# A change to a kernel

A Trainium2 kernel in raw Bass. Each change is traced through the code before it is run; then its result is given, and at the end why.

## The inputs

From the reference program:

~~~python
D_MODEL = 1024
BATCH = 1
SEQ = 2048
DEPTH = 1
DEC_BATCH = 8
DEC_SEQ = 1
PAST_LEN = 16384
PAGE_SIZE = 128
D_MIX = D_MODEL
W_A = D_MIX // 2
W_B = D_MIX - W_A
CHUNK = 128
H_A = 4
P_A = W_A // H_A
GROUP_B = 16
G_B = W_B // GROUP_B
N_STATE = 64
D_IN = 2 * W_A + W_B
N_EXPERTS = 16
N_EXPERT_GROUPS = 4
EXPERTS_PER_GROUP = N_EXPERTS // N_EXPERT_GROUPS
TOP_K = 2
D_FF_EXPERT = D_MODEL // 4
DEEPNORM_ALPHA = (2 * DEPTH) ** 0.25
DEEPNORM_BETA = (8 * DEPTH) ** -0.25
LN_EPS = 1e-5
DT_MIN = 1e-3
DT_MAX = 1e-1
kernel_name = "hymba_gmlp_s5_sharedrouter_moe_step"
~~~

The reference program's inputs, by name, type and shape:

~~~text
x_prompt: float32 [1, 2048, 1024]
x_sample: float32 [8, 1, 1024]
state_ssm_re: float32 [1, 8, 32, 64]
state_ssm_im: float32 [1, 8, 32, 64]
w_in: float32 [1, 1024, 1536]
w_out: float32 [1, 1024, 1024]
ln_v_g: float32 [1, 512]
ln_v_b: float32 [1, 512]
w_s: float32 [1, 4, 128, 128]
b_s: float32 [1, 4, 128]
ssm_a_re: float32 [1, 32, 64]
ssm_a_im: float32 [1, 32, 64]
ssm_log_dt: float32 [1, 32]
ssm_b_re: float32 [1, 32, 64, 16]
ssm_b_im: float32 [1, 32, 64, 16]
ssm_c_re: float32 [1, 32, 16, 64]
ssm_c_im: float32 [1, 32, 16, 64]
ssm_d: float32 [1, 32, 16]
w_glu: float32 [1, 32, 16, 16]
b_glu: float32 [1, 32, 16]
ln1_g: float32 [1, 1024]
ln1_b: float32 [1, 1024]
ln2_g: float32 [1, 1024]
ln2_b: float32 [1, 1024]
w_router: float32 [1024, 16]
router_bias: float32 [16]
w_gate: float32 [1, 16, 1024, 256]
w_up: float32 [1, 16, 1024, 256]
w_down: float32 [1, 16, 256, 1024]
~~~

## The kernel

This version passes the check below. Parts that the changes do not touch are left out, as marked.

~~~python
from contextlib import ExitStack, contextmanager
import concourse.bass as bass
from concourse import mybir
P = 128
F32 = mybir.dt.float32
I32 = mybir.dt.int32
F32R = mybir.dt.float32r
HIGH = -4096
PARTS = ((0, 0), (0, 1), (1, 0))
U32 = mybir.dt.uint32
ACT = mybir.ActivationFunctionType
ALU = mybir.AluOpType
AX = mybir.AxisListType.X
D = 1024
KD = D // P
SEQ = 2048
NS = 8
WA = 512
FT = WA // P
HA = 4
G, Q, N = 32, 16, 64
PAIRS = G // 2
L = 16
# ... lines 24 to 28 left out
CH = SEQ // P
E = 16
EG = 4
FF = 256
# ... lines 33 to 35 left out
ROUND = 12582912.0
PI_IN = 3.1415925
class Place:
    END = 229344
    def __init__(self, nc, at):
        self.nc, self.at = nc, at
    def __call__(self, name, shape, dt=F32):
        size = 4
        for n in shape[1:]:
            size *= n
        assert self.at + size <= self.END, f"{name} ends at {self.at + size}"
        tensor = self.nc.alloc_sbuf_tensor_at(name, shape, dt, offset=self.at)
        self.at += -(-size // 32) * 32
        return tensor
class Chain:
    def __init__(self, engine, sem):
        self.engine, self.sem, self.n, self.base = engine, sem, 0, None
    def value(self):
        return self.n if self.base is None else self.base + self.n
    def __call__(self, instruction):
        instruction.then_inc(self.sem, 1)
        self.n += 1
        self.engine.wait_ge(self.sem, self.value())
    def mark(self, instruction):
        instruction.then_inc(self.sem, 1)
        self.n += 1
    def settle(self):
        self.engine.wait_ge(self.sem, self.value())
    def enter(self, i, per):
        self.before, self.per = self.n, per
        self.base, self.n = i * per + self.before, 0
    def leave(self, times):
        assert self.n == self.per, f"{self.n} steps an iteration, not {self.per}"
        self.base, self.n = None, self.before + times * self.per
def hybrid_step(nc, a, o):
    ctx = ExitStack()
    with ctx, nc.allow_non_contiguous_dma(reason="small parameters are laid out by state"):
        KB = 1024
        keep = Place(nc, 17408)
        def sb(name, shape, dt=F32, where=keep):
            return where(name, shape, dt)
        held = []
        def phase_sem(name):
            held.append(nc.alloc_semaphore(name))
            return held[-1]
        def sems(names):
            return [phase_sem(n) for n in names.split()]
# ... lines 83 to 89 left out
        def dram(name, shape, dt=F32):
            return nc.dram_tensor(name, shape, dt).ap()
        u_dram = dram("u_blocks", [WA, L, K])
        us_dram = dram("u_sample", [NS, WA])
        sq_dram = dram("sq_mats", [PAIRS, P, 2, 4 * P])
        k_dram = dram("k_lags", [(L + HALF - 1) * Q, WA])
# ... lines 96 to 102 stand in the diff
        acc_dram = dram("acc_rows", [SEQ + NS + 2 * P, D])
        ident = sb("ident", [P, P])
# ... lines 105 to 108 left out
        early_at = keep.at
# ... lines 110 to 112 left out
        cb_at = keep.at
# ... lines 114 to 124 left out
        base = keep.at
# ... lines 126 to 155 left out
        with phase() as ph:
# ... lines 157 to 205 left out
            def _(sp):
# ... lines 207 to 287 left out
            def _(gp):
                gp.memset(ident[:], 0.0).then_inc(id_zero, 1)
                gp.wait_ge(id_zero, 1)
                gp.affine_select(out=ident[:], in_=ident[:], compare_op=ALU.not_equal, fill=1.0, base=0,
                                 pattern=[[-1, P]], channel_multiplier=1).then_inc(id_ready, 1)
# ... lines 293 to 304 left out
                gp.affine_select(out=d_row[:], in_=d_row[:], compare_op=ALU.is_equal, fill=0.0, base=Q - P,
                                 pattern=[[0, G], [-1, Q]], channel_multiplier=1).then_inc(d_masked, 1)
# ... lines 307 to 311 left out
                def q_pair(pair, b):
                    sh = [P, L, Q]
# ... lines 314 to 340 left out
            def _(act):
# ... lines 342 to 413 left out
                def low(c):
                    i = c // 2
                    for h in range(2):
                        part = (slice(None), i % 2, slice(4 * h, 4 * h + 4), slice(c % 2 * P, (c % 2 + 1) * P))
                        dve.wait_ge(x_hi_set, 2 * c + h + 1)
                        v.tensor_tensor(xt[1][part], tp[h][:, :].rearrange("p (k n) -> p k n", k=4),
                                        xt[0][part].bitcast(F32), ALU.subtract).then_inc(x_lo_set, 1)
# ... lines 421 to 725 left out
        with phase() as ph:
# ... lines 727 to 748 left out
            TB = K // 8
# ... lines 750 to 833 left out
                def root(c, b):
                    gp.wait_ge(var_set, c + 1)
                    gp.tensor_tensor(rs[:, b, 1:2], rs[:, b, 0:1], half_n[:], ALU.pow).then_inc(rstd_set, 1)
# ... lines 837 to 865 left out
            def _(dve):
# ... lines 867 to 903 left out
                STEPS = 4 + K.bit_length() - 1
# ... lines 905 to 923 left out
                def gate_tile(c, b):
# ... lines 925 to 927 left out
                    for h in range(HA):
                        part = v.scalar_tensor_tensor(gt[:, b % 2, h * P:(h + 1) * P], pg[b % 2][:, h, :], g_col[:, h:h + 1],
# ... lines 930 to 1032 left out
        with phase() as ph:
# ... lines 1034 to 1051 left out
            ts = sb("ts", [P, 4, PAIRS, NS], where=ps_)
# ... lines 1053 to 1072 left out
            ptr = [ph.enter_context(nc.psum_tensor(f"p_turn{i}", [P, 4, P], F32)) for i in range(2)]
# ... lines 1074 to 1144 left out
            def _(act):
# ... lines 1146 to 1191 left out
            def _(dve):
# ... lines 1193 to 1247 left out
                def carried():
# ... lines 1249 to 1254 left out
                    sh = [P, PAIRS, NS]
# ... lines 1256 to 1288 left out
            def _(pe):
# ... lines 1290 to 1304 left out
                def outputs(pair, slot, first):
# ... lines 1306 to 1315 left out
                    for r in range(2):
                        for g in range(2):
                            rows = slice(g * N, (g + 1) * N)
# ... lines 1319 to 1349 left out
                def carried_in():
                    pe.wait_ge(h0_in, 32)
                    flat = ptr[1][:, :, :].rearrange("p a b -> p (a b)")
# ... lines 1353 to 1401 left out
        TILES = CH + 1
        BIG = 1e30
        ROWS = SEQ + NS
        NT = (2 * ROWS + E * (P - 1)) // P
        GS = 4
        NT += -NT % GS
        late = Place(nc, base + 153 * KB)
        scores = sb("scores", [P, TILES, E], where=late)
        GU = 2 * KD * FF
# ... lines 1411 to 1424 stand in the diff
            z = sb("z", [P, 2, D], where=pt)
            x1 = sb("x1", [P, 2, D], where=pt)
            ax1 = sb("ax1", [P, 2, D], where=pt)
# ... lines 1428 to 1434 left out
            ag = sb("ag1", [P, 2, 2], where=pt)
            rs = sb("rs1", [P, 2, 2], where=pt)
# ... lines 1437 to 1444 stand in the diff
            SEL = 6
            w4, w16_, rb = (sb(n, [P, k], where=tmp_s) for n, k in (("w4", EG), ("w16r", E), ("rb", E)))
            s_bi, s_m1, s_mid = (sb(n, [P, SEL, E], where=tmp_s) for n in ("s_bi", "s_m1", "s_mid"))
            s_p6 = sb("s_p6", [P, SEL, EG, 6], where=tmp_s)
# ... lines 1449 to 1457 stand in the diff
            ptr = [ph.enter_context(nc.psum_tensor(f"p_x1t{i}", [P, 4, P], F32)) for i in range(2)]
# ... lines 1459 to 1467 stand in the diff
            wd_high, wd_low = sems("d_wd_high d_wd_low")
            FIRST_D = AUNITS + BUNITS + CUNITS + GUNITS
# ... lines 1470 to 1480 left out
            def high_of(t):
                return yb_r[:, t] if t >= 0 else cb_high[:]
# ... lines 1483 to 1488 stand in the diff
                return (y[:, bass.ds(p - 1, 1)].rearrange("p o f n -> p (o f) n") for y in (ya, yb))
            block = ph.enter_context(nc.Block())
            @block.sync
            def _(sp):
# ... lines 1493 to 1495 left out
                for dst, name in ((g1_row, "ln1_g"), (b1_row, "ln1_b")):
                    sp.dma_start(dst[:], bass.AP(tensor=a[name].tensor, offset=0, ap=[[0, P], [1, D]])).then_inc(row_in, 16)
                sp.dma_start(w_r[:, :, 0:E], a["w_router"].rearrange("(k p) e -> p k e", p=P)).then_inc(wr_in, 16)
                def rows_in(p, b):
                    sp.wait_ge(x1_set, p + 1)
                    sp.dma_start(z[:, b, :], a["x_prompt"][0, bass.ds(p * P + P, P), :]).then_inc(z_in[b], 16)
# ... lines 1502 to 1512 stand in the diff
                stores(1, 1)
                for n in range(2):
                    rows = slice(SEQ + NS + n * P, SEQ + NS + n * P + P)
                    sp.dma_start(acc_dram[rows, :], ax1[:, 1, :]).then_inc(ax1_stored[1], 16)
                def units_in(p):
                    sp.wait_ge(mix_low, p * 2 + 2)
# ... lines 1519 to 1528 left out
                for p in range(2, CH + 1):
# ... lines 1530 to 1532 left out
                    if p < CH - 1:
                        rows_in(p, p % 2)
# ... lines 1535 to 1540 stand in the diff
                    sp.wait_ge(s[0], (CH // 2 + 1) * 16)
                sp.wait_ge(x1_stored[1], CH // 2 * 16)
                sp.wait_ge(ax1_stored[1], (CH // 2 + 2) * 16)
            @block.gpsimd
            def _(gp):
                def low(c, b, n=P):
                    for h, src in enumerate(mixer(c)):
                        part = slice(h * FT, (h + 1) * FT)
                        gp.wait_ge(mix_high, c * 2 + h + 1)
                        gp.tensor_tensor(mixt[1][:, b, part, 0:n], src, mixt[0][:, b, part, 0:n].bitcast(F32),
                                         ALU.subtract).then_inc(mix_low, 1)
                def root(c, b, n=P):
                    gp.wait_ge(var_set, c + 1)
                    gp.tensor_tensor(rs[0:n, b, 1:2], rs[0:n, b, 0:1], neg_half[0:n], ALU.pow).then_inc(rstd_set, 1)
# ... lines 1555 to 1563 left out
                gp.wait_ge(sc_zero, 2)
                gp.affine_select(out=live[:], in_=live[:], compare_op=ALU.is_ge, fill=0.0, base=NS - 1,
                                 pattern=[[0, 1]], channel_multiplier=-1).then_inc(sel_set, 1)
                io = dict(allow_small_or_imprecise_dtypes=True)
                gp.dma_start(rb[:], bass.AP(tensor=a["router_bias"].tensor, offset=0, ap=[[0, P], [1, E]])).then_inc(rb_in, 16)
                gp.iota(w4[:], [[-1, EG]], base=EG, channel_multiplier=0, **io).then_inc(sel_set, 1)
                gp.iota(w16_[:], [[-1, E]], base=E, channel_multiplier=0, **io).then_inc(sel_set, 1)
# ... lines 1571 to 1577 stand in the diff
                root(0, 0, NS)
# ... lines 1579 to 1610 stand in the diff
                    if not first:
                        act.wait_ge(o_prod, c - 1)
                    for h, src in enumerate(mixer(c)):
                        nc.scalar.copy(mixt[0][:, b, h * FT:(h + 1) * FT, 0:n], src).then_inc(mix_high, 1)
# ... lines 1615 to 1673 left out
            def _(dve):
                v = nc.vector
                ch = Chain(dve, ddch)
                def select(lo, n, have, sample=False, rows=P):
                    dve.wait_ge(r_set, have)
                    tt, ts, stt, rd = v.tensor_tensor, v.tensor_scalar, v.scalar_tensor_tensor, v.tensor_reduce
# ... lines 1680 to 1683 left out
                    bi, m1, mid = s_bi[0:rows, 0:n], s_m1[0:rows, 0:n], s_mid[0:rows, 0:n]
                    p6, gs, gq = s_p6[0:rows, 0:n], s_gs[0:rows, 0:n], s_gq[0:rows, 0:n]
                    red, s1, s2 = s_red[0:rows, 0:n], s_s1[0:rows, 0:n], s_s2[0:rows, 0:n]
# ... lines 1687 to 1694 left out
                    def first_max(x, weight, mid, out, k):
                        sh = [rows, n, k]
# ... lines 1697 to 1715 left out
                    if sample:
                        ch.settle()
                        for one in (oh1, oh2):
# ... lines 1719 to 1724 stand in the diff
                    for m in range(2):
                        cols = slice(m * SUP, (m + 1) * SUP)
                        v.scalar_tensor_tensor(z[0:n, b, cols], z[0:n, b, cols], ALPHA, po[b][m][0:n, :], ALU.mult,
                                               ALU.add).then_inc(z_set, 1)
                def norm(c, b, first, half, n=P):
                    dve.wait_ge(z_set, c * 2 + 2)
# ... lines 1731 to 1752 left out
                def units(p):
# ... lines 1754 to 1756 left out
                    for u, t in STEPS_D[p]:
                        v.tensor_tensor(low_of(t), raw_of(t), high_of(t).bitcast(F32), ALU.subtract).then_inc(wd_low, 1)
                dve.wait_ge(row_in, 32)
                residual(0, 0, 0, NS)
                norm(0, 0, True, 0, NS)
                residual(1, 1, 0)
# ... lines 1763 to 1777 stand in the diff
                norm(CH, 0, False, CH // 2)
                turn(CH, 0)
                select(CH + 1 - SEL, SEL, CH + 1, True)
            @block.tensor
            def _(pe):
# ... lines 1783 to 1850 left out
                pe.wait_ge(z_set, CH * 2)
# ... lines 1852 to 1855 left out
                gather_parts(CH, False)
        with phase() as ph:
# ... lines 1858 to 1878 stand in the diff
            spare, nothing = sb("spare_e", [P, 1], where=late), sb("nothing", [P, 1], where=late)
            gi, si = sb("gi", [P, GS], U32, where=late), sb("si", [P, 2], U32, where=late)
            pt = Place(nc, base)
            xh, xl = sb("xg_high", [P, 2, KD, P], F32R, where=pt), sb("xg_low", [P, 2, KD, P], F32R, where=pt)
            yo = sb("yo", [P, 2, D], where=pt)
            sl = sb("sl", [P, 2, FF], where=pt)
            hh = sb("hh", [P, 2, FF], where=pt)
# ... lines 1886 to 1894 stand in the diff
            st2, ag2 = sb("st2", [P, TILES, 2, 6], where=rows), sb("ag2", [P, TILES, 2], where=rows)
            var2, rstd2 = sb("var2", [P, TILES], where=rows), sb("rstd2", [P, TILES], where=rows)
# ... lines 1897 to 1899 left out
            rows = Place(nc, ya_at)
# ... lines 1901 to 1907 left out
            zi_at = base + 53 * KB + 2 * GU * 4
# ... lines 1909 to 1911 left out
            zi_early = sb("zi_early", [P, EARLY, D], where=Place(nc, early_at))
            rows = Place(nc, zi_at)
# ... lines 1914 to 1920 stand in the diff
            pt_xx = ph.enter_context(nc.psum_tensor("p_xt", [P, 2, 4, P], F32))
# ... lines 1922 to 1935 stand in the diff
            added = [phase_sem(f"added{i}") for i in range(2)]
            BY_ACT = 9
# ... lines 1938 to 1956 left out
            def _(sp):
# ... lines 1958 to 1966 left out
                def raw_landed(e):
                    sp.wait_ge(gu_in[e % 2], (e // 2 + 1) * 32)
                    sp.sem_inc(raw_ready, 1)
# ... lines 1970 to 1975 stand in the diff
                    down(e)
                for e in range(2):
# ... lines 1978 to 1997 left out
                sp.wait_ge(te_set, 3)
                real = [sp.value_load(tab_r[0:1, n:n + 1], min_val=16, max_val=NT * 8) for n in range(2)]
                for n in range(2):
                    sp.wait_ge(added[n], real[n])
# ... lines 2002 to 2007 stand in the diff
                for n, c in enumerate(ORDER):
                    if KINDS[n] in "PQ":
                        sp.wait_ge(lifted, 2 * lifts(n))
# ... lines 2011 to 2016 left out
                sp.wait_ge(y_stored, TILES * 16)
            @block.gpsimd
            def _(gp):
                gp.memset(nothing[:], 0.0).then_inc(nothing_set, 1)
                gp.wait_ge(nothing_set, 1)
                def gather(i, b, first):
# ... lines 2023 to 2028 stand in the diff
                    gp.indirect_dma_start(xg[:, b, :], None, x1_dram,
                                          bass.IndirectOffsetOnAxis(ap=gi[:, b:b + 1], axis=0)).then_inc(xg_in[b], 16)
                def add(i, b, first):
                    if first:
                        gp.wait_ge(lists_set, 2)
                    else:
                        gp.wait_ge(added[b], (i - b) * 8)
                    gp.tensor_copy(si[:, b:b + 1], s_idx[:, bass.ds(i, 1)]).then_inc(si_set, 1)
                    gp.wait_ge(si_set, i + 1)
                    gp.wait_ge(yo_act, i + 1)
                    gp.wait_ge(yo_dve, i + 1)
# ... lines 2040 to 2053 stand in the diff
                for b in range(GS):
                    gather(GS + b, b, False)
                    add(b, b % 2, b < 2)
# ... lines 2057 to 2091 left out
            @block.vector
            def _(dve):
                v = nc.vector
# ... lines 2095 to 2141 stand in the diff
                ch(ts(tix[:], tix_row, float(E - 1), None, ALU.min))
                ch(ts(tab[0:1, 1, :], tix[:], 1.0, None, ALU.add))
# ... lines 2144 to 2152 stand in the diff
                for n in range(2):
                    ch(ts(tab_r[:, n:n + 1], te[:, E - 1:E], 1.0 - n, None, ALU.add))
                ch(ts(tab_r[:], tab_r[:], 1, None, ALU.logical_shift_right))
                ch(ts(tab_r[:], tab_r[:], 4, None, ALU.logical_shift_left))
                v.memset(var2[:], 1.0).then_inc(te_set, 1)
                def turn(i, b):
                    for h in range(2):
                        part = slice(h * 4, h * 4 + 4)
                        dve.wait_ge(xt_hi, i * 2 + h + 1)
                        low = tt(xl[:, b, part, :], pt_x[h], xh[:, b, part, :].bitcast(F32), ALU.subtract)
                    low.then_inc(xt_lo, 1)
                def prep(i, slot, cs):
                    for c in cs:
                        at = slice(c * QG, (c + 1) * QG)
                        dve.wait_ge(hi_set, i * 4 + 4 + c + 1)
                        low = tt(wgu[:, slot, 1, at], raw[:, slot, at], wgu[:, slot, 0, at].bitcast(F32), ALU.subtract)
                        low.then_inc(prep_done if c == 3 else low_set, 1)
                def hidden(i, b, first):
# ... lines 2171 to 2177 stand in the diff
                    tt(ht[1][:, b], pt_h[:, :, :], ht[0][:, b].bitcast(F32), ALU.subtract).then_inc(ht_set, 1)
                def result(i, b, first):
# ... lines 2180 to 2182 left out
                    v.tensor_copy(yo[:, b, SUP:D], pd[1][:, :]).then_inc(yo_dve, 1)
                def step(i, b, begun=2, last=False):
# ... lines 2185 to 2243 left out
            def _(act):
# ... lines 2245 to 2273 left out
                def step(i, b, begun=2, last=False):
# ... lines 2275 to 2292 left out
                def result(i, b, first):
                    act.wait_ge(d_prod, i + 2)
                    if not first:
                        act.wait_ge(added[b], (i - b) * 8)
# ... lines 2297 to 2308 stand in the diff
                for i in range(4):
                    step(i, i % 2, i // 2)
# ... lines 2311 to 2359 left out
            @block.tensor
            def _(pe):
# ... lines 2362 to 2388 stand in the diff
                        pe.wait_ge(xt_lo, i)
                    for k in range(KD):
# ... lines 2391 to 2429 left out
                def step(i, g, start=False, last=False):
# ... lines 2431 to 2478 left out
~~~

## The check

Each version is built for the chip and then run in the instruction-level simulator with its race detector on. The run must end, and the outputs must be finite and agree with the reference within bounds. A version can fail by a data race, a semaphore race, a deadlock, NaN or inf, wrong values, a read of memory that it has not written, or a refusal by the build. The simulator fills memory that was never written with NaN and refuses most reads of bytes that still belong to an earlier tile.

## Change 1, to the kernel above

~~~diff
--- before.py
+++ after.py
@@ -96,7 +96,8 @@
         XH = 2 * P
         NH = SEQ // XH
         xt_dram = [dram(f"x_turned_{n}", [NH, P, KD * XH]) for n in ("high", "low")]
-        x1_dram = dram("x1_rows", [SEQ + NS, D])
+        XW = D + E
+        x1_dram = dram("x1_rows", [SEQ + NS, XW])
         wd_dram = [dram(f"w_down_{n}", [E, P, 4 * SUP]) for n in ("high", "low")]
         wd_src = a["w_down"][0].rearrange("e (p k) (h f) -> e p (k h) f", p=P, h=2)
         NUNITS = 4 * E
@@ -1411,14 +1412,17 @@
         QG = GU // 4
         steady = Place(nc, mixs_at)
         i48, i128 = sb("i48", [P, NT], where=steady), sb("i128", [P, P], where=steady)
-        thr, id1, valid = (sb(n, [P, TILES], where=steady) for n in ("thr", "id1", "valid"))
+        id1, xslot = sb("id1", [P, TILES], where=steady), sb("xslot", [1, NT], where=steady)
         padrow, ones_e = sb("padrow", [P, NT], where=steady), sb("ones_e", [P, E], where=steady)
         below = sb("below", [P, P], F32R, where=steady)
         late_ones = Place(nc, base - P * 4 - 32)
         ones2, less = sb("ones2", [P, P], F32R, where=late_ones), sb("less", [2, 1], where=late_ones)
         assert late_ones.at <= base
-        reset = sb("reset", [P, E, TILES], where=steady)
-        ones_f = sb("ones_f", [P, P], where=steady)
+        CHOICES = {6: (0, 4), 10: (4, 4), 13: (8, 3)}
+        LAST = sum(n for _, n in CHOICES.values())
+        comb = sb("comb", [P, TILES, E], where=steady)
+        cum = sb("cum", [P, LAST + 1, E], F32R, where=steady)
+        ones_f = sb("ones_f", [P, P], where=Place(nc, late.at))
         assert steady.at <= mixs_at + 2 * WA * 4
         with phase() as ph:
             pt = Place(nc, base)
@@ -1437,8 +1441,9 @@
             neg_half = sb("neg_half", [P, 1], where=pt)
             assert pt.at <= base + 153 * KB, pt.at - base
             kept = Place(nc, k_lag_at)
-            oh1, oh2 = (sb(n, [P, TILES, E], where=kept) for n in ("oh1", "oh2"))
-            msk = sb("msk", [P, TILES, E], F32R, where=kept)
+            oh12 = sb("oh12", [P, 2, TILES, E], where=kept)
+            oh1, oh2 = oh12[:, 0], oh12[:, 1]
+            msk = sb("msk", [P, TILES + 1, E], F32R, where=kept)
             gate_k = sb("gate_k", [P, 2, TILES], where=kept)
             assert kept.at <= k_lag_at + 2 * WA * 4
             tmp_s = Place(nc, us_at)
@@ -1449,9 +1454,11 @@
             s_gs, s_gq = sb("s_gs", [P, SEL, EG], where=tmp_s), sb("s_gq", [P, SEL, EG], where=tmp_s)
             s_red, s_s1, s_s2 = (sb(n, [P, SEL], where=tmp_s) for n in ("s_red", "s_s1", "s_s2"))
             live = sb("live", [P, 1], where=tmp_s)
+            part_k = sb("part_k", [P, 2, SEL, E], where=Place(nc, early_at))
+            assert 2 * SEL * E * 4 <= cb_at - early_at
             RG = P // 4
             w_r = sb("w_r", [P, KD, RG], where=tmp_s)
-            late_d = Place(nc, late.at)
+            late_d = Place(nc, late.at + P * 4)
             rq, fold = sb("rq", [P, P], where=late_d), sb("fold", [P, E], where=late_d)
             assert tmp_s.at <= base - P * 4 - 32
             po = [[ph.enter_context(nc.psum_tensor(f"p_out{i}{n}", [P, SUP], F32)) for n in range(2)] for i in range(2)]
@@ -1459,9 +1466,9 @@
             prt = ph.enter_context(nc.psum_tensor("p_router", [P, E], F32))
             prq = ph.enter_context(nc.psum_tensor("p_parts", [P, P], F32))
             (row_in, wr_in, half_set, mix_high, mix_low, o_prod, z_set, var_set, rstd_set, x1_set, ax1_set, x1_turned, x1t_act,
-             x1t_dve, r_prod, r_set, sc_zero, ddch, rb_in, sel_set, consts, wo_high, wo_low, rq_prod, rq_set, fold_set) = sems("""row1_in wr_in half_set mix_high mix_low o_prod z_set var1_set
+             x1t_dve, r_prod, r_set, sc_zero, ddch, rb_in, sel_set, consts, wo_high, wo_low, rq_prod, rq_set, fold_set, chosen, comb_set, dgch) = sems("""row1_in wr_in half_set mix_high mix_low o_prod z_set var1_set
              rstd1_set x1_set ax1_set x1_turned x1t_act x1t_dve r_prod r_set sc_zero ddch
-             rb_in sel_set consts wo_high wo_low rq_prod rq_set fold_set""")
+             rb_in sel_set consts wo_high wo_low rq_prod rq_set fold_set chosen comb_set dgch""")
             z_in = [phase_sem(f"z_in{i}") for i in range(2)]
             x1_stored = [phase_sem(f"x1_stored{i}") for i in range(2)]
             wd_ld, wd_st = ([phase_sem(f"d_wd_{k}{i}") for i in range(2)] for k in ("in", "stored"))
@@ -1483,6 +1490,14 @@
             def landed(p, of, each):
                 return sum(len(u) for q, u in STEPS_D.items() if q <= p and (q - p) % of == 0) * each
             ax1_stored = [phase_sem(f"ax1_stored{i}") for i in range(2)]
+            comb_stored = phase_sem("comb_stored")
+            def combine(gp, ch, lo, n):
+                at = slice(lo, lo + n)
+                for k, one in enumerate((oh1, oh2)):
+                    ch.mark(gp.tensor_tensor(part_k[:, k, 0:n], one[:, at, :], gate_k[:, k, at].unsqueeze(2).broadcast_to([P, n, E]), ALU.mult))
+                ch.settle()
+                by_rank = comb[:, at, :].rearrange("p t (j g) -> p t g j", g=EG)
+                return gp.tensor_tensor(by_rank, *(part_k[:, k, 0:n].rearrange("p t (g j) -> p t g j", g=EG) for k in range(2)), ALU.add)
             def mixer(p):
                 if isinstance(p, int) and p == 0:
                     return mixs_t[:, 0:FT, :], mixs_t[:, FT:KD, :]
@@ -1502,11 +1517,11 @@
                 def stores(p, b):
                     rows = bass.ds(p * P - P, P)
                     sp.wait_ge(x1_set, p + 1)
-                    sp.dma_start(x1_dram[rows, :], x1[:, b, :]).then_inc(x1_stored[b], 16)
+                    sp.dma_start(x1_dram[rows, 0:D], x1[:, b, :]).then_inc(x1_stored[b], 16)
                     sp.wait_ge(ax1_set, p + 1)
                     sp.dma_start(acc_dram[rows, :], ax1[:, b, :]).then_inc(ax1_stored[b], 16)
                 rows_in(0, 0)
-                sp.dma_start(x1_dram[SEQ:, :], x1[0:NS, 0, :]).then_inc(x1_stored[0], 16)
+                sp.dma_start(x1_dram[SEQ:, 0:D], x1[0:NS, 0, :]).then_inc(x1_stored[0], 16)
                 sp.wait_ge(ax1_set, 1)
                 sp.dma_start(acc_dram[SEQ:SEQ + NS, :], ax1[0:NS, 0, :]).then_inc(ax1_stored[0], 16)
                 rows_in(1, 1)
@@ -1535,6 +1550,12 @@
                     stores(p, p % 2)
                     if p - 2 in STEPS_D:
                         units_out(p - 2)
+                    if p - 2 in CHOICES:
+                        lo, n = CHOICES[p - 2]
+                        sp.wait_ge(comb_set, list(CHOICES).index(p - 2) + 1)
+                        sp.dma_start(x1_dram[lo * P:(lo + n) * P, D:].rearrange("(t p) e -> p t e", p=P),
+                                     comb[:, lo:lo + n, :]).then_inc(comb_stored, 16)
+                sp.wait_ge(comb_stored, len(CHOICES) * 16)
                 for b in range(2):
                     sp.wait_ge(wd_st[b], landed(CH + b, 2, 32))
                 for s in (x1_stored, ax1_stored):
@@ -1571,7 +1592,9 @@
                 for part in (oh1, oh2, gate_k):
                     gp.memset(part[:], 0.0).then_inc(sel_set, 1)
                 gp.wait_ge(sel_set, 6)
-                gp.tensor_copy(msk[:], oh1[:]).then_inc(sel_set, 1)
+                gp.tensor_copy(msk[:, 0:TILES], oh1[:]).then_inc(sel_set, 1)
+                gp.tensor_copy(msk[:, TILES:], oh1[:, 0:1]).then_inc(sel_set, 1)
+                gp.tensor_copy(cum[:, 0:1], oh1[:, 0:1]).then_inc(sel_set, 1)
                 gp.memset(neg_half[:], -0.5).then_inc(half_set, 1)
                 gp.wait_ge(half_set, 1)
                 low(2, 0)
@@ -1579,32 +1602,38 @@
                 low(3, 1)
                 root(1, 1)
                 gp.iota(i48[:], [[1, NT]], base=0, channel_multiplier=0, **io).then_inc(consts, 1)
-                gp.iota(i128[:], [[1, P]], base=0, channel_multiplier=0, **io).then_inc(consts, 1)
-                gp.iota(thr[:], [[P, TILES]], base=0, channel_multiplier=0, **io).then_inc(consts, 1)
+                gp.iota(i128[:], [[2, P]], base=1 - P, channel_multiplier=0, **io).then_inc(consts, 1)
                 gp.iota(id1[:], [[P, TILES]], base=1, channel_multiplier=1, **io).then_inc(consts, 1)
                 gp.iota(padrow[:], [[0, NT // 2], [P, 2]], base=ROWS + 1, channel_multiplier=1, **io).then_inc(consts, 1)
-                gp.memset(valid[:], 1.0).then_inc(consts, 1)
+                gp.iota(xslot[:], [[0, NT // GS], [XW, GS]], base=D, channel_multiplier=0, **io).then_inc(consts, 1)
                 gp.memset(ones_f[:], 1.0).then_inc(consts, 1)
                 gp.memset(ones_e[:], 1.0).then_inc(consts, 1)
-                gp.memset(reset[:], 1.0).then_inc(consts, 1)
+                gp.iota(less[:], [[0, 1]], base=0, channel_multiplier=-1, **io).then_inc(consts, 1)
+                gp.wait_ge(consts, 8)
+                gp.tensor_copy(ones2[:], ones_f[:]).then_inc(consts, 1)
                 gp.wait_ge(consts, 9)
-                gp.memset(reset[:, :, 0:1], 0.0).then_inc(consts, 1)
-                gp.affine_select(out=valid[:, CH:CH + 1], in_=valid[:, CH:CH + 1], compare_op=ALU.is_ge, fill=0.0,
-                                 base=NS - 1, pattern=[[0, 1]], channel_multiplier=-1).then_inc(consts, 1)
-                gp.tensor_copy(ones2[:], ones_f[:]).then_inc(consts, 1)
-                gp.iota(less[:], [[0, 1]], base=0, channel_multiplier=-1, **io).then_inc(consts, 1)
-                gp.wait_ge(consts, 13)
                 gp.affine_select(out=ones_f[:], in_=ones_f[:], compare_op=ALU.is_gt, fill=0.0, base=0,
                                  pattern=[[1, P]], channel_multiplier=-1).then_inc(consts, 1)
-                gp.wait_ge(consts, 14)
+                gp.wait_ge(consts, 10)
                 gp.tensor_copy(below[:], ones_f[:]).then_inc(consts, 1)
-                with gp.Fori(1, CH // 2 - 1) as i:
-                    for b in range(2):
-                        low(i * 2 + 2 + b, b)
-                        root(i * 2 + b, b)
+                ch = Chain(gp, dgch)
+                gp.wait_ge(sel_set, 9)
+                def count(step):
+                    lo, n = CHOICES[step]
+                    gp.wait_ge(chosen, list(CHOICES).index(step) + 1)
+                    combine(gp, ch, lo, n).then_inc(comb_set, 1)
+                    for t in range(lo, lo + n):
+                        ch(gp.tensor_tensor(cum[:, t + 1], cum[:, t].bitcast(F32), msk[:, t].bitcast(F32), ALU.add))
+                for p in range(2, CH - 2):
+                    low(p + 2, p % 2)
+                    root(p, p % 2)
+                    if p - 2 in CHOICES:
+                        count(p - 2)
                 low(CH, 0)
-                for p in range(CH - 2, CH + 1):
-                    root(p, p % 2)
+                root(CH - 2, 0)
+                root(CH - 1, 1)
+                count(CH - 3)
+                root(CH, 0)
             @block.scalar
             def _(act):
                 def high(c, b, first=False, n=P):
@@ -1719,6 +1748,7 @@
                             ch.mark(ts(one[:, CH, :], one[:, CH, :], live[:, 0:1], None, ALU.mult))
                         ch(ts(gate_k[:, :, CH], gate_k[:, :, CH], live[:, 0:1], None, ALU.mult))
                     ch(tt(ms, o1, o2, ALU.add))
+                    dve.sem_inc(chosen, 1)
                 def residual(c, b, half, n=P):
                     dve.wait_ge(z_in[b], (half + 1) * 16)
                     dve.wait_ge(o_prod, c + 1)
@@ -1763,15 +1793,16 @@
                 dve.wait_ge(wg_stored, GUNITS * 32)
                 turn(0, 0, True, NS)
                 norm(1, 1, True, 0)
-                CHOICES = {6: (0, 4), 10: (4, 4), 13: (8, 3)}
                 for c in range(2, CH):
                     residual(c, c % 2, c // 2)
                     turn(c - 1, 1 - c % 2, c == 2)
                     norm(c, c % 2, False, c // 2)
                     units(c - 2)
                     if c == 4:
-                        dve.wait_ge(sel_set, 7)
+                        dve.wait_ge(sel_set, 9)
                         dve.wait_ge(rb_in, 16)
+                        dve.wait_ge(consts, 11)
+                        ch(v.tensor_scalar(i128[:], i128[:], 0.5, None, ALU.mult))
                     if c in CHOICES:
                         select(*CHOICES[c], c - 1)
                 residual(CH, 0, CH // 2)
@@ -1858,21 +1889,18 @@
             pt = Place(nc, base)
             def tmp(name, shape, dt=F32):
                 return sb(name, shape, dt, where=pt)
-            m1, pos = tmp("m1", [P, TILES, E]), tmp("pos", [P, TILES, E])
-            tot_e, inc_e = (tmp(n, [P, E, TILES]) for n in ("tot_e", "inc_e"))
-            red = tmp("red", [P, 2, TILES])
-            rowf, tilef = (tmp(n, [P, 2, TILES]) for n in ("rowf", "tilef"))
-            posi, posj = tmp("posi", [P, 2, TILES], I32), tmp("posj", [P, 2, TILES], I32)
+            pos, mine = tmp("pos", [P, TILES, E]), tmp("mine", [P, 2, TILES, E])
+            red, rowf, tilef = (tmp(n, [P, 2, TILES]) for n in ("red", "rowf", "tilef"))
+            first = tmp("first", [P, E])
             nt, te = tmp("nt", [P, E]), tmp("te", [P, E])
             past, of_tile, tix, tsl = tmp("past", [P, E]), tmp("of_tile", [P, 2]), tmp("tix", [1, NT]), tmp("tsl", [1, NT])
             lst, pad = tmp("lst", [P, NT]), tmp("pad", [P, NT])
-            tilehot, hot = tmp("tilehot", [P, 2, TILES, 2, NT]), tmp("hot", [P, 2, TILES, NT])
+            hot = tmp("hot", [P, 2, TILES, NT], F32R)
             assert pt.at <= base + 35 * KB, pt.at - base
-            rowhot = sb("rowhot", [P, 2, TILES, P], where=Place(nc, base + 35 * KB))
-            gates = sb("gates", [P, NT], where=late)
+            rowhot = sb("rowhot", [P, 2, TILES, P], F32R, where=Place(nc, base + 35 * KB))
             g_idx, s_idx = sb("g_idx", [P, NT], U32, where=late), sb("s_idx", [P, NT], U32, where=late)
-            small = Place(nc, base + 51 * KB)
-            tab = sb("tab", [P, 5, NT], I32, where=small)
+            small = Place(nc, base + 51 * KB + 512)
+            tab = sb("tab", [P, 6, NT], I32, where=small)
             tab_r = sb("tab_r", [P, 2], I32, where=small)
             assert small.at <= base + 53 * KB
             tab_e = sb("tab_e", [P, E], I32, where=late)
@@ -1886,9 +1914,9 @@
             ht = [sb(f"ht_{n}", [P, 2, 2, P], F32R, where=pt) for n in ("high", "low")]
             assert pt.at <= base + 32 * KB
             pt = Place(nc, base + 35 * KB)
-            xg = sb("xg", [P, GS, D], where=pt)
-            assert pt.at <= base + 53 * KB
-            assert pt.at <= base + 51 * KB
+            xg = sb("xg", [P, GS, XW], where=pt)
+            xg_all = sb("xg_all", [P, GS * XW], where=Place(nc, base + 35 * KB))
+            assert pt.at <= base + 51 * KB + 512
             rows = Place(nc, base + 35 * KB)
             g2_row, b2_row = sb("g2_row", [P, D], where=rows), sb("b2_row", [P, D], where=rows)
             rows = Place(nc, base + 32 * KB)
@@ -1914,7 +1942,8 @@
             b_high, b_parts = (sb(n, [2, D], F32R, where=rows) for n in ("b_high", "b_parts"))
             diag = sb("diag", [P, 2, P], where=rows)
             assert rows.at <= zi_at + EARLY * D * 4
-            b_both = sb("b_both", [2, D], where=Place(nc, base + 47 * KB))
+            b_both = sb("b_both", [2, D], where=Place(nc, zi_at + 3 * D * 4))
+            assert rows.at <= zi_at + 3 * D * 4
             def row_of(c):
                 return zi_early[0:tokens(c), c, :] if c < EARLY else zi[0:tokens(c), c, :]
             pg = [ph.enter_context(nc.psum_tensor(f"p_gu{i}", [P, 2, FF], F32)) for i in range(2)]
@@ -1922,14 +1951,14 @@
             pt_x = [pt_xx[:, h] for h in range(2)]
             pt_h = ph.enter_context(nc.psum_tensor("p_ht", [P, 2, P], F32))
             pd = [ph.enter_context(nc.psum_tensor(f"p_d{i}", [P, SUP], F32)) for i in range(2)]
-            p_ls = ph.enter_context(nc.psum_tensor("p_list", [P, 2, NT], F32))
+            p_ls = ph.enter_context(nc.psum_tensor("p_list", [P, NT], F32))
             (nothing_set, cnt_prod, tables_set, hot_set, list_prod, lists_set, raw_ready, wd_ready, hi_set, prep_done,
              edch, gi_set, si_set, x_turned, xt_hi, xt_lo, gu_prod, silu_set, h_set, h_turned, ht_set, d_prod, yo_act,
              yo_dve, te_set, row2_in, half_set, var_set, rstd_set, g_set, centred, scaled, shifted, y_stored,
-             tile_set, tile_turned, diag_set, lift_prod, lifted, b_split, mean_set, ssq_set, fdch, spun, ht_high, low_set, id_set, row_set, ids_put, gates_put) = sems("""nothing_set cnt_prod tables_set2 hot_set list_prod
+             tile_set, tile_turned, diag_set, lift_prod, lifted, b_split, mean_set, ssq_set, fdch, spun, ht_high, low_set, row_set, comb_set, comb_in, egch) = sems("""nothing_set cnt_prod tables_set2 hot_set list_prod
              lists_set raw_ready wd_ready w_high_set prep_done edch gi_set si_set xg_turned xg_act xg_dve gu_prod silu_set hh_set h_turned
              ht_set d_prod yo_act yo_dve te_set row2_in half2_set var2_set rstd2_set g_set centred scaled shifted
-             y_stored tile_set tile_turned diag_set lift_prod lifted b_split mean_set ssq_set fdch spun ht_high w_low_set id_set row_set ids_put gates_put""")
+             y_stored tile_set tile_turned diag_set lift_prod lifted b_split mean_set ssq_set fdch spun ht_high w_low_set row_set comb_set2 comb_in egch""")
             acc_in = [phase_sem(f"acc_in{c}") for c in range(TILES)]
             gu_in = [phase_sem(f"gu_in{i}") for i in range(2)]
             wd_in = [phase_sem(f"wd_in{i}") for i in range(2)]
@@ -1970,6 +1999,9 @@
                 def down_landed(e):
                     sp.wait_ge(wd_in[e % 2], (e // 2 + 1) * 32)
                     sp.sem_inc(wd_ready, 1)
+                sp.wait_ge(comb_set, 1)
+                sp.dma_start(x1_dram[LAST * P:SEQ, D:].rearrange("(t p) e -> p t e", p=P), comb[:, LAST:CH, :]).then_inc(comb_in, 16)
+                sp.dma_start(x1_dram[SEQ:, D:], comb[0:NS, CH, :]).then_inc(comb_in, 16)
                 for e in range(2):
                     gate_up(e)
                 for e in range(2):
@@ -2002,6 +2034,7 @@
                 rows_in([c for c in ORDER if c < EARLY or c == CH])
                 sp.wait_ge(prep_done, NT)
                 sp.wait_ge(x_turned, NT)
+                sp.wait_ge(h_set, NT - 2)
                 for dst, name in ((g2_row, "ln2_g"), (b_both, "ln2_b"), (b2_row, "ln2_b")):
                     sp.dma_start(dst[:], bass.AP(tensor=a[name].tensor, offset=0, ap=[[0, dst.shape[0]], [1, D]])).then_inc(row2_in, 16)
                 rows_in([c for c in ORDER if EARLY <= c < CH])
@@ -2023,6 +2056,7 @@
                     if not first:
                         gp.wait_ge(xg_in[b], (i - b) * (16 // GS))
                         gp.wait_ge(x_turned, i - GS + 1)
+                        gp.wait_ge(h_set, i - GS + 1)
                     gp.tensor_copy(gi[:, b:b + 1], g_idx[:, bass.ds(i, 1)]).then_inc(gi_set, 1)
                     gp.wait_ge(gi_set, i + 1)
                     gp.tensor_tensor(spare[:], nothing[:], nothing[:], ALU.add)
@@ -2040,14 +2074,8 @@
                     gp.tensor_tensor(spare[:], nothing[:], nothing[:], ALU.add)
                     gp.indirect_dma_start(acc_dram, bass.IndirectOffsetOnAxis(ap=si[:, b:b + 1], axis=0),
                                           yo[:, b, :], None, compute_op=ALU.add).then_inc(added[b], 16)
-                st_ = [P, TILES, NT]
-                gp.wait_ge(id_set, 1)
-                for k in range(2):
-                    gp.wait_ge(hot_set, k + 1)
-                    gp.tensor_tensor(tilehot[:, k, :, 0, :], hot[:, k], id1[:].unsqueeze(2).broadcast_to(st_), ALU.mult).then_inc(ids_put, 1)
-                rest = [P, TILES - BY_ACT, NT]
-                gp.tensor_tensor(tilehot[:, 1, BY_ACT:, 1, :], hot[:, 1, BY_ACT:], gate_k[:, 1, BY_ACT:].unsqueeze(2).broadcast_to(rest),
-                                 ALU.mult).then_inc(ids_put, 1)
+                combine(gp, Chain(gp, egch), LAST, SEL).then_inc(comb_set, 1)
+                gp.wait_ge(comb_in, 32)
                 gp.wait_ge(lists_set, 1)
                 for b in range(GS):
                     gather(b, b, True)
@@ -2095,47 +2123,37 @@
                 ch = Chain(dve, edch)
                 tt, ts, stt, rd = v.tensor_tensor, v.tensor_scalar, v.scalar_tensor_tensor, v.tensor_reduce
                 dve.wait_ge(cnt_prod, 1)
-                cnt, pre = (pd[n][:, 0:TILES * E].rearrange("p (t g j) -> p t g j", g=EG, j=E // EG) for n in (1, 0))
-                by_rank = "p (j g) t -> p t g j"
-                ch(v.tensor_copy(tot_e[:].rearrange(by_rank, g=EG), cnt))
-                flat = "p e t -> p (e t)"
-                ch(v.tensor_tensor_scan(inc_e[:].rearrange(flat), reset[:].rearrange(flat), tot_e[:].rearrange(flat), 0.0,
-                                        ALU.mult, ALU.add))
-                by_e = [P, E, TILES]
-                ch(tt(reset[:], inc_e[:, :, TILES - 1:TILES].broadcast_to(by_e), thr[:].unsqueeze(1).broadcast_to(by_e), ALU.is_gt))
-                ch(rd(nt[:], reset[:], axis=AX, op=ALU.add))
-                ch(ts(nt[:], nt[:], 1.0, None, ALU.max))
+                pre = pd[0][:, 0:TILES * E].rearrange("p (t e) -> p t e", e=E)
+                cnt = pd[0][:, TILES * E:(TILES + 1) * E].rearrange("p (g j) -> p j g", g=EG)
+                by_rank = "p (j g) -> p j g"
+                HALF_TILE = (P - 1) / 2
+                ch(ts(nt[:].rearrange(by_rank, g=EG), cnt, HALF_TILE, 1.0 / P, ALU.add, ALU.mult))
+                ch(ts(nt[:], nt[:], ROUND, None, ALU.add))
+                ch(ts(nt[:], nt[:], -ROUND, 1.0, ALU.add, ALU.max))
                 ch(v.tensor_tensor_scan(te[:], ones_e[:], nt[:], 0.0, ALU.mult, ALU.add))
-                ts(tab_e[:], te[:], 1.0, None, ALU.add).then_inc(te_set, 1)
-                ch(tt(nt[:], te[:], nt[:], ALU.subtract))
-                ch(tt(inc_e[:], inc_e[:], tot_e[:], ALU.subtract))
-                ch(stt(inc_e[:], nt[:].unsqueeze(2).broadcast_to(by_e), float(P), inc_e[:], ALU.mult, ALU.add))
-                ch(tt(pos[:].rearrange("p t (g j) -> p t g j", g=EG), pre, inc_e[:].rearrange(by_rank, g=EG), ALU.add))
-                for k, oh in enumerate((oh1, oh2)):
-                    ch(tt(m1[:], oh[:], pos[:], ALU.mult))
-                    ch(rd(red[:, k, :], m1[:], axis=AX, op=ALU.add))
-                ch(v.tensor_copy(posi[:], red[:]))
-                ch(ts(posj[:], posi[:], P - 1, None, ALU.bitwise_and))
-                ch(v.tensor_copy(rowf[:], posj[:]))
-                ch(ts(posj[:], posi[:], 7, None, ALU.logical_shift_right))
-                ch(v.tensor_copy(tilef[:], posj[:]))
-                tt(id1[:], id1[:], valid[:], ALU.mult).then_inc(id_set, 1)
-                sh, st_ = [P, TILES, P], [P, TILES, NT]
-                dve.wait_ge(id_set, 1)
+                ch(stt(first[:].rearrange("p (g j) -> p j g", g=EG), te[:].rearrange(by_rank, g=EG), -HALF_TILE / P,
+                       nt[:].rearrange(by_rank, g=EG), ALU.add, ALU.subtract))
+                ch(stt(pos[:], first[:].unsqueeze(1).broadcast_to([P, TILES, E]), float(P), pre, ALU.mult, ALU.add))
+                ch(tt(mine[:], oh12[:], pos[:].unsqueeze(1).broadcast_to([P, 2, TILES, E]), ALU.mult))
+                ch(rd(red[:], mine[:], axis=AX, op=ALU.add))
+                ch(ts(tilef[:], red[:], 1.0 / P, ROUND, ALU.mult, ALU.add))
+                ch(ts(tilef[:], tilef[:], -ROUND, None, ALU.add))
+                ch.mark(stt(rowf[:], tilef[:], -float(P), red[:], ALU.mult, ALU.add))
+                st_ = [P, TILES, NT]
                 for k in range(2):
                     tt(hot[:, k], i48[:].unsqueeze(1).broadcast_to(st_), tilef[:, k, :].unsqueeze(2).broadcast_to(st_),
                        ALU.is_equal).then_inc(hot_set, 1)
-                for k in range(2):
-                    tt(rowhot[:, k], i128[:].unsqueeze(1).broadcast_to(sh), rowf[:, k, :].unsqueeze(2).broadcast_to(sh),
-                       ALU.is_equal).then_inc(row_set, 1)
+                    ch.settle()
+                    for c in range(TILES):
+                        ts(rowhot[:, k, c], i128[:], rowf[:, k, c:c + 1], id1[:, c:c + 1], ALU.is_equal, ALU.mult).then_inc(row_set, 1)
                 ch(ts(past[:], te[:], id1[:, 0:1], None, ALU.is_lt))
                 rd(of_tile[:, 0:1], past[:], axis=AX, op=ALU.add).then_inc(tile_set, 1)
                 ch(tt(past[:], past[:], te[:], ALU.mult))
                 rd(of_tile[:, 1:2], past[:], axis=AX, op=ALU.max).then_inc(tile_set, 1)
+                ts(tab_e[:], te[:], 1.0, None, ALU.add).then_inc(te_set, 1)
                 dve.wait_ge(list_prod, 1)
-                ch(ts(lst[:], p_ls[:, 0, :], -1.0, None, ALU.add))
-                ch(ts(pad[:], lst[:], 0.0, None, ALU.max))
-                v.tensor_copy(g_idx[:], pad[:]).then_inc(lists_set, 1)
+                ts(g_idx[:], p_ls[:, :], -1.0, 0.0, ALU.add, ALU.max).then_inc(lists_set, 1)
+                ch(ts(lst[:], p_ls[:, :], -1.0, None, ALU.add))
                 dve.wait_ge(tile_turned, 1)
                 tix_row, tfl_row = (pg[1][0:1, k, 0:NT] for k in range(2))
                 ch(ts(tab[0:1, 3, :], tfl_row, 1.0, None, ALU.add))
@@ -2144,9 +2162,8 @@
                 ch(ts(tab[0:1, 0, :], tab[0:1, 1, :], 1, None, ALU.bitwise_and))
                 ch(v.tensor_copy(tsl[:], tab[0:1, 0, :]))
                 ch(ts(tab[0:1, 2, :], tsl[:], -1.0, 1.0, ALU.mult, ALU.add))
+                ch(tt(tab[0:1, 5, :], tix[:], xslot[:], ALU.add))
                 ts(tab[0:1, 4, :], tix[:], 2.0, float(E), ALU.add, ALU.min).then_inc(te_set, 1)
-                ch(v.tensor_copy(gates[:], p_ls[:, 1, :]))
-                dve.wait_ge(lists_set, 1)
                 ch(stt(pad[:], lst[:], 0.0, padrow[:], ALU.is_lt, ALU.mult))
                 ch(tt(pad[:], lst[:], pad[:], ALU.add))
                 v.tensor_copy(s_idx[:], pad[:]).then_inc(lists_set, 1)
@@ -2171,7 +2188,8 @@
                     dve.wait_ge(silu_set, i + 1)
                     if not first:
                         dve.wait_ge(h_turned, i - 1)
-                    v.scalar_tensor_tensor(hh[:, b, :], pg[b][:, 1, :], gates[:, bass.ds(i, 1)], sl[:, b, :], ALU.mult,
+                    at = dve.value_load(tab[0:1, 5, bass.ds(i, 1)], min_val=D, max_val=GS * XW - 1)
+                    v.scalar_tensor_tensor(hh[:, b, :], pg[b][:, 1, :], xg_all[:, bass.ds(at, 1)], sl[:, b, :], ALU.mult,
                                            ALU.mult).then_inc(h_set, 1)
                 def tail(i, b, first):
                     dve.wait_ge(ht_high, i + 1)
@@ -2297,12 +2315,6 @@
                     nc.scalar.copy(yo[:, b, 0:SUP], pd[0][:, :]).then_inc(yo_act, 1)
                 act.wait_ge(raw_ready, 1)
                 high(1)
-                act.wait_ge(hot_set, 1)
-                for c in range(TILES):
-                    nc.scalar.mul(tilehot[:, 0, c, 1, :], hot[:, 0, c, :], gate_k[:, 0, c:c + 1]).then_inc(gates_put, 1)
-                act.wait_ge(hot_set, 2)
-                for c in range(BY_ACT):
-                    nc.scalar.mul(tilehot[:, 1, c, 1, :], hot[:, 1, c, :], gate_k[:, 1, c:c + 1]).then_inc(gates_put, 1)
                 act.wait_ge(te_set, 2)
                 act.wait_ge(lists_set, 2)
                 turn_b(0, 0)
@@ -2362,27 +2374,31 @@
                 t = nc.tensor
                 pe.sem_inc(d_prod, 1)
                 flat = msk[:].rearrange("p t e -> p (t e)")
-                t.matmul(pd[0][:, 0:TILES * E], below[:], flat, start=True, stop=True)
-                t.matmul(pd[1][:, 0:TILES * E], ones2[:], flat, start=True, stop=True).then_inc(cnt_prod, 1)
+                t.matmul(pd[0][:, 0:(TILES + 1) * E], below[:], flat, start=True, stop=False)
+                t.matmul(pd[0][:, 0:LAST * E], ones2[:], cum[:, 0:LAST].rearrange("p t e -> p (t e)"), start=False, stop=False)
+                rest = pd[0][:, 0:(TILES + 1) * E].rearrange("p (t e) -> p t e", e=E)
+                n = TILES + 1 - LAST
+                t.matmul(rest[:, LAST:], ones2[:], cum[:, LAST:LAST + 1].broadcast_to([P, n, E]), start=False, stop=False)
+                for c in range(LAST, TILES):
+                    n = TILES - c
+                    mm = t.matmul(rest[:, c + 1:], ones2[:], msk[:, c:c + 1].broadcast_to([P, n, E]), start=False, stop=(c == TILES - 1))
+                mm.then_inc(cnt_prod, 1)
                 def idle_products(n):
                     for _ in range(n):
                         mm = t.matmul(pt_h[:, 0, :], ident[:], ident[:], start=True, stop=True)
                     mm.then_inc(spun, 1)
-                idle_products(48)
+                idle_products(18)
                 for k in range(2):
-                    pe.wait_ge(row_set, k + 1)
-                    pe.wait_ge(ids_put, (1, 3)[k])
-                    pe.wait_ge(gates_put, (TILES, TILES + BY_ACT)[k])
+                    pe.wait_ge(hot_set, k + 1)
                     for c in range(TILES):
-                        mm = t.matmul(p_ls[:, :, :].rearrange("p a b -> p (a b)"), rowhot[:, k, c, :],
-                                      tilehot[:, k, c].rearrange("p a b -> p (a b)"), start=(k == 0 and c == 0),
-                                      stop=(k == 1 and c == TILES - 1))
+                        pe.wait_ge(row_set, k * TILES + c + 1)
+                        mm = t.matmul(p_ls[:, :], rowhot[:, k, c], hot[:, k, c], start=(k + c == 0), stop=(k == 1 and c == TILES - 1))
                 mm.then_inc(list_prod, 1)
                 pe.wait_ge(tile_set, 2)
                 for k in range(2):
                     mm = t.transpose(pg[1][0:1, k, 0:P], of_tile[:, k:k + 1], ident[:])
                 mm.then_inc(tile_turned, 1)
-                idle_products(32)
+                idle_products(10)
                 def turn(i, b, first):
                     pe.wait_ge(xg_in[b], (i - b) * (16 // GS) + 16)
                     if not first:
~~~

### Trace

1. The diff, in order.
- `x1_dram` rows widen to `XW = D + E` = 1040.
- Steady buffers: `thr`, `valid` and `reset` go; `xslot`, `comb` and `cum` come; `ones_f` moves to `late.at`.
- `oh12` joins `oh1`/`oh2`; `msk` gains a tile.
- `part_k` is at `early_at`, and `late_d` moves up 512 B.
- New semaphores are `chosen`, `comb_set`, `dgch`, `comb_stored`, `comb_in`, `egch`.
- Stores narrow to `0:D`, and expert weights go to columns `D:`.
- The GpSimd constants are recounted; its loop is unrolled with `count`.
- DVE signals `chosen`, halves `i128`, and waits for `sel_set` 9 and `consts` 11.
- Last phase: the temporaries at `base` are laid out anew, `hot`/`rowhot` become F32R, `xg` widens, `tab` gets a sixth row, and `b_both` moves.
- SP and the gather wait on `h_set`; `tilehot`, `gates` and their products go.
- Routing arithmetic, `hidden` and PE counting are rewritten.

2. Space. Steady: 192+512+96+192+192+64+512+1088+768 = 3616, limit 4096. Kept: 2176+1152+160 = 3488, limit 4096. `xg`: 4·1040·4 = 16640, so 35840+16640 = 52480, limit 52736. With NT = 48, `tab` is 1152 and `tab_r` 32: 52736+1184 = 53920, limit 54272. All fit.

3. Constant counts. `i48, i128, id1, padrow, xslot, ones_f, ones_e, less` make 8; `ones2` 9; `affine_select` 10; `below` 11. `sel_set`: 6 plus three copies is 9. DVE's waits at c == 4 match, and GpSimd reaches the `consts` increments after `root(1, 1)`, which needs only `var_set` 2. No cycle.

4. Can `count` deadlock? GpSimd at p = 8 runs `low(10)`, `root(8)`, then waits `chosen` 1, raised by DVE at c = 6. SP at p = 8 waits `comb_set` 1; the row loads for c = 8 left at p = 6. At the end, `count(13)` follows `root(15)`, whose rows left at p = 13, and SP waits `comb_set` 3 at p = 15. It proceeds.

5. Counting on PE. The first product covers 18·16 = 288 columns of `pd[0]` with start=True, which clears the bank's bits; the Trainium skill's PSUM page says later products without that flag add where the bit is set. `cum` serves tiles 0..10, `cum[11]` serves tiles 11..17, and c = 11..16 adds to tiles c+1..17, with n = 17−c matching. Tile 17 of `msk` is zero below, so it holds totals. Correct.

6. Rounding. `(cnt+63.5)/128` gives 0.496 for 0, 0.504 for 1, 1.496 for 128 and 1.504 for 129: a ceiling, then max 1. `pos` is 128·tile+row−63.5; `tilef` rounds to tile; `rowf` is row−63.5, and `i128` is (2p−127)/2. A dead token has `rowf` 0, which no half-integer equals. Ids reach 2056, twelve bits, which survive a mask that clears 12 low bits (`HIGH = -4096`). Values hold.

7. Weights. `comb` uses the (j g) order, as do `nt` and `te`. Column `D + XW·(i%4) + tix` peaks at 3·1040+1024+15 = 4159 = `GS * XW - 1`. A padded slot takes row 0's finite weight and scatters to a padding row. Rows 0..10, 11..15 and the sample tile all get columns `D:` before `gp.wait_ge(comb_in, 32)` passes.

8. Reuse of `xg`. The gather for i waits `h_set` i−3, so the DVE reader of i−4 is done. SP's `g2_row` and `b2_row` cover 8192 B of slots 0 and 1 (slot 2 starts at 8320); tiles 44 and 45 are covered by `h_set` 46. Closed. `b_both` now lies at `zi_at + 3*D*4`; what else lives there depends on left-out lines, so nothing is concluded from it.

9. Temporaries at `base` share bytes with `xh`, also placed first at `base`. `xh` is `[P, 2, KD, P]`: slot 0 is bytes 0..4095, slot 1 is 4096..8191. New offsets: `pos` 0..1087; `mine` 1088..3263; `red` 3264, `rowf` 3424, `tilef` 3584 (160 each); `first` 3744; `nt` 3808; `te` 3872..3935. So `te` is now in slot 0, second half (2048..4095).

10. Where did it stand before? `m1`, `pos`, `tot_e`, `inc_e` take 4·1088 = 4352; `red`, `rowf`, `tilef`, `posi`, `posj` take 800, to 5152; `nt` 5152; `te` 5216. (Step 9's rule of 32-byte rounding is applied to both.) That was slot 1.

11. Who reads `te` last? After `v.tensor_copy(s_idx[:], pad[:]).then_inc(lists_set, 1)` DVE runs `ch(ts(tab_r[:, n:n + 1], te[:, E - 1:E], ...))` for n = 0, 1. Its byte address is 3932..3935. Only then comes `v.memset(var2[:], 1.0).then_inc(te_set, 1)`, making `te_set` 3.

12. Who writes slot 0 first? ACT waits `act.wait_ge(te_set, 2)` and `act.wait_ge(lists_set, 2)`, then `turn_b(0, 0)`. Its body is left out, but DVE's `turn` waits `xt_hi` i·2+h+1 and subtracts `xh[:, b, part, :]` from `pt_x[h]`, so the high parts of tile 0 come from ACT before DVE's turn. `te_set` 2 is met by `tab_e` and by row 4 of `tab`; `lists_set` 2 by `s_idx`. All three precede the `te` reads.

13. Could another chain close it? Tile 0's transpose needs `xg_in[0]`, whose gather needs `lists_set` 1 and `comb_in` 32. Neither follows the `tab_r` reads. DVE's first signal after them is `te_set` 3, which SP waits for and ACT does not before `turn_b(0, 0)`. The engines run independently without a semaphore between them, as the Trainium skill's architecture overview states. Nothing printed orders ACT's write of bytes 3932..3935 after DVE's read.

14. Why was slot 1 safe? A later turn on PE carries `pe.wait_ge(xt_lo, i)`; for tile 1 that needs DVE's `low` of tile 0, which follows the `tab_r` reads in DVE's stream. The old place was ordered by that wait, and the new one is not.

15. Weighing. Arithmetic, counts, space and gather reuse hold. The concrete fault is the `te` read against ACT's write of `xh` slot 0, created by the shrunken temporaries. Gathers probably delay ACT enough for correct values, but the race detector needs an order. The forecast is a data race; the residual doubt is the left-out body of `turn_b`.

Verdict before the run: it fails with a data race (chance of passing: 22 in 100).

### Result

The version failed with a data race.

~~~text
RaceCondition: Single-core race (core 0)
WRITE(xg_high_8445) without proper synchronization with prior op READ(te_8427) which is DVE instruction #1429, but this WRITE is only synchronized with DVE instructions through #1427.
Prior Instruction I-9279 : DVE TensorScalarPtr wait:S[edch]>=24 out=[dt.int32@tab_r_8439_set+1:[[2, 128], [1, 1]]] in=[dt.float32@te_8427_set+15:[[16, 128], [1, 1]], 0] op0=AluOpType.add reverse0=False op1=AluOpType.bypass reverse1=False apply_transpose=False is_tensor_scalar_addr=False is_scalar_tensor_tensor=False is_tensor_tensor_scan=False negate_second_output=False  update:S[edch]++1
Current Instruction I-10313 : ACT TensorCopy out=[dt.float32r@xg_high_8445_set+512:[[2048, 128], [1, 512]]] in=[dt.float32@p_xt_set+512:[[1024, 128], [1, 512]]]  update:S[xg_act]++1
~~~

## Trying a fix

Steps 9 to 12 found it: I-9279 is the n = 1 `tab_r` read of `te` element 15, bytes 3932..3935; I-10313 writes `xh` elements 512..1023, bytes 2048..4095. ACT must wait for `te_set` 3, the first signal after both reads.

~~~diff
--- before.py
+++ after.py
@@ -2316,5 +2316,5 @@
                 act.wait_ge(raw_ready, 1)
                 high(1)
-                act.wait_ge(te_set, 2)
+                act.wait_ge(te_set, 3)
                 act.wait_ge(lists_set, 2)
                 turn_b(0, 0)
~~~

The increment to 3 sits on the `var2` memset, issued after `ch` has settled both `te` reads, so ACT's first `xh` write follows them. DVE's printed lines before that memset wait on nothing ACT does after this point, so no cycle appears. The other temporaries are last read before `lists_set` 2 or `te_set` 2. The doubt is a hidden second fault, chiefly `b_both` at its new place, loaded after only `h_set` 46. Chance of passing: 73 in 100.

The patched version read memory that it had not written, or went out of bounds.

~~~text
RuntimeError: Attempt to read data for sbuf tensor xg_all_8453 (id: 205) accessed memory that's potentially conflicting with
  - xg_8452 (line 47, 
~~~

### A second try, on top of the first

The first race is gone; a fault it hid now shows. The message, cut after `line 47,`, says a read through `xg_all` meets bytes belonging to `xg`. The change allocates both at `base + 35 * KB`, 16640 bytes each. Gathers write only `xg`; `hidden` reads its gate through `xg_all`, a second tensor nobody writes. The gate needs a flat view of `xg` itself, which leaves the three-dimensional uses alone. One more new place is tightened: `b_both` sits at `zi_at + 3*D*4`, where `zi_at` is `base + 85 KB`. One `wgu` slot is 2·4096·4 = 32 KB, so those bytes are likely slot 1 weights. `h_set` 46 ends only tile 45; 48 ends all.

~~~diff
--- before.py
+++ after.py
@@ -1916,5 +1916,5 @@
             pt = Place(nc, base + 35 * KB)
             xg = sb("xg", [P, GS, XW], where=pt)
-            xg_all = sb("xg_all", [P, GS * XW], where=Place(nc, base + 35 * KB))
+            xg_all = xg[:, :, :].rearrange("p g d -> p (g d)")
             assert pt.at <= base + 51 * KB + 512
             rows = Place(nc, base + 35 * KB)
@@ -2035,5 +2035,5 @@
                 sp.wait_ge(prep_done, NT)
                 sp.wait_ge(x_turned, NT)
-                sp.wait_ge(h_set, NT - 2)
+                sp.wait_ge(h_set, NT)
                 for dst, name in ((g2_row, "ln2_g"), (b_both, "ln2_b"), (b2_row, "ln2_b")):
                     sp.dma_start(dst[:], bass.AP(tensor=a[name].tensor, offset=0, ap=[[0, dst.shape[0]], [1, D]])).then_inc(row2_in, 16)
~~~

The view keeps offsets 0..4159, so `at` still picks column D + expert of slot i%4, now in the tensor the gather wrote; `g d` is contiguous. Space is unchanged. Waiting for `h_set` 48 orders `b_both` after every gate and up product. It would deadlock only if something waits `row2_in` before the last `hidden`, which is unlikely. Wrong gate values or another hidden fault remain possible. Chance of passing: 70 in 100.

The patched version passed the check.

The run confirms that `te_set` 3 and the flat view of `xg` remove both reported faults; nothing was run on a chip. "The first signal after both reads" is false: `edch` rises earlier, though no other engine is printed waiting for it. `h_set` 48 rests on a guess about left-out lines, was not tested alone and may order more than needed. The try's "only if something waits `row2_in`" is too narrow: the wait holds back every later SP step, the row loads included; the run ended, so nothing needed one of them sooner. `te_set` 3 holds ACT's first `xh` write until the `tab_r` steps are done. Placing `te` in bytes that are free until its last read would also serve.

## Why change 1 failed

The rule, from the Trainium skill's architecture overview: engines run independently and are ordered only through semaphores. Before the change `te` lay in slot 1 of `xh`, where the wait on `xt_lo` likely protected it.

A chip has no ordering here either. An early write would corrupt `tab_r`, hence the counts SP waits for on `added[n]`; the few DVE steps involved make that timing-dependent (not run).

The second fault has its own rule: the simulator refuses most reads through one tensor of bytes that another tensor still owns, so where such a read takes under a second shape data written under the first, both shapes have to be of one tensor, as with a view. Both tensors were placed at the same address with the same size, so a chip would read the same bytes either way: for this fault the view only quiets the check.

The trace in hindsight. Steps 9 to 13 decided it, and the first message bears out the offsets, the half of slot 0 and the reader.

Step 13 is false in "DVE's first signal after them is `te_set` 3": both reads and both shifts of `tab_r` raise `edch` through `ch` first. No printed wait of another engine uses `edch`, so the finding stands.

Step 12 rested on the left-out body of `turn_b`, and the message settles it. Step 14 rested on the left-out calls of `turn`, which decide whether `pe.wait_ge(xt_lo, i)` runs; that this wait protected slot 1 before is likely, not shown.

Steps 7 and 8 checked the gate's offset and the reuse of `xg`, but not that the read goes through `xg_all`, another tensor; the second message showed that. Step 8 left `b_both` open. The patched version passed with `h_set` 48, which does not show whether 46 was too early.

To carry over. When temporaries that share bytes with a later buffer are resized or moved, recompute each offset and slot, and compare the last read of each with the exact signal that the buffer's first writer waits for. Where data written under one shape of a buffer is read under a second shape, give it that shape through a view, not through a second allocation.
